# A change to a kernel

A Trainium2 kernel in raw Bass. Each change is traced through the code before it is run; then its result is given, and at the end why.

## The inputs

From the reference program:

~~~python
D_MODEL = 1024
BATCH = 1
SEQ = 512
DEPTH = 2
N_MEM = 256
BLOCK_Q = 128
MIX_WIDTH = D_MODEL
MEM_WIDTH = D_MODEL // 4
MAIN_WIDTH = MIX_WIDTH - MEM_WIDTH
MEM_HEADS = 4
MEM_DIM = MEM_WIDTH // MEM_HEADS
MLA_V = 64
MLA_HEADS = MAIN_WIDTH // MLA_V
MLA_NOPE = 64
MLA_ROPE = 32
MLA_QK = MLA_NOPE + MLA_ROPE
Q_LORA = 384
KV_LORA = 256
ROPE_THETA = 10000.0
MAX_POS_OFFSET = 4096
FOX_DIM = 64
FOX_HEADS = MAIN_WIDTH // FOX_DIM
EPS = 1e-6
N_A = (DEPTH + 1) // 2
N_B = DEPTH // 2
A_IN = Q_LORA + KV_LORA + MLA_ROPE + MEM_WIDTH + MIX_WIDTH
B_IN = 3 * MAIN_WIDTH + FOX_HEADS + MEM_WIDTH + MIX_WIDTH
CHUNK = 64
HGRN_BLOCK = 16
SB_BLOCK = 128
N_EVEN = (DEPTH + 1) // 2
N_ODD = DEPTH // 2
A_HEADS = 4
A_DK = 128
A_DV = 128
A_QK = A_HEADS * A_DK
A_V = A_HEADS * A_DV
B_HEADS = 4
B_HD = 128
B_WIDTH = B_HEADS * B_HD
P_EVEN = 2 * A_QK + 2 * A_V + 3 * B_WIDTH
MIX_EVEN = A_V + B_WIDTH
C_HEADS = 8
C_DQK = 64
C_DV = 128
C_QK = C_HEADS * C_DQK
C_V = C_HEADS * C_DV
def setup_inputs(seed=0):
    out = dict(first_inputs(seed))
    for name, value in second_inputs(seed + 1).items():
        if name != "x":
            out[name + "_2"] = value
    return out
def setup_inputs(seed=0):
    import zlib
    import numpy as np
    out = dict(_drawn_inputs(seed))
    spreads = {}
    factors = {'norm_pre': 2.839,
     'norm_post': 4.898,
     'mem_norm': 8.0,
     'q_norm_a': 6.825,
     'kv_norm_a': 4.431,
     'ada_b_2': 2.892,
     'norm_mix_g_2': 8.0,
     'norm_ffn_g_2': 8.0,
     'hgrn_norm_g_2': 8.0,
     'odd_conv_b_2': 64.0,
     'odd_norm_g_2': 64.0,
     'ffn_conv_b_2': 21.402,
     'final_g_2': 8.195,
     'odd_conv_w_2': 5.505}
    for name, (base, spread) in spreads.items():
        noise = np.random.default_rng([zlib.crc32(name.encode()), seed]).standard_normal(out[name].shape)
        drawn = base * np.exp(spread * noise) if base else spread * noise
        out[name] = jnp.asarray(drawn.astype(out[name].dtype))
    for name, factor in factors.items():
        out[name] = (out[name] * factor).astype(out[name].dtype)
    return out
~~~

## The kernel

This version passes the check below. Parts that the changes do not touch are left out, as marked.

~~~python
from contextlib import ExitStack
import numpy as np
import concourse.bass as bass
from concourse import mybir
P = 128
S = 512
NB = S // P
D = 1024
KT = D // P
M = 256
DEPTH = 2
EPS = 1e-6
HEADS = 12
MEM_HEADS = 4
Q_LORA, KV_LORA, ROPE, NOPE = 384, 256, 32, 64
MLA_SCALE = float(NOPE + ROPE) ** -0.5
HD = 64
# ... lines 18 to 21 left out
HG_HEADS = 4
ML_HEADS = 8
RING = 3
# ... lines 25 to 30 stand in the diff
AX_X = mybir.AxisListType.X
F32 = mybir.dt.float32
# ... lines 33 to 36 left out
WIDE = [S - P * j for j in range(NB)]
OFF = [0, 512, 896, 1152]
PACK = sum(WIDE)
TRI_BANK = [(0, 0), (1, 0), (2, 0), (2, 256)]
VEC_ROWS = {}
# ... lines 42 to 53 left out
SPLIT_AT, _at = {}, 0
# ... lines 55 to 57 left out
    SPLIT_AT[_n] = _at
    _at += _k
C_ID, C_ONE, C_NINCL, C_NONE, C_CAUSAL, C_ROT, C_FREQ = 0, 128, 256, 384, 512, 640, 672
C_COLS = 673
HG_LEVELS = [1, 2, 4, 8, 16, 32, 64]
# ... lines 63 to 70 left out
    half = ROPE // 2
# ... lines 72 to 81 left out
    before = np.where(t <= s, -1e30, 0.0).astype(np.float32)
    return np.concatenate([c, m.reshape(P, -1), before], axis=1)
def weight_plan(a):
    def k8(name, w, lo, hi):
        v = w.rearrange("(t p) n -> p t n", p=P)
        return [(name, v[:, :, c:min(c + CHUNK, hi)], KT, min(CHUNK, hi - c)) for c in range(lo, hi, CHUNK)]
    plan = []
    ada = [("ada", c[1], KT, CHUNK) for l in range(DEPTH) for c in k8("ada", a["ada_w_2"][l], 0, 6 * D)]
    def add(chunks, per=0):
        for n, c in enumerate(chunks):
            plan.append(c)
            for _ in range((n + 1) * per // len(chunks) - n * per // len(chunks)):
                plan.append(ada.pop(0))
# ... lines 95 to 106 left out
    add(k8("in_b.f", w, 3 * MAIN, 3 * MAIN + P) + k8("in_b.v", w, 2 * MAIN, 3 * MAIN)
        + k8("in_b.qm", w, 2316, 2572) + k8("in_b.gate", w, 2572, 3596) + k8("in_b.q", w, 0, MAIN)
# ... lines 109 to 116 stand in the diff
        v = a["ffn_w_out_2"][l].rearrange("(t p) n -> p t n", p=P)
        for lo, hi in FFN_PARTS:
            for x, g in zip(k8(f"ffn{l}.a", w, lo * P, hi * P), k8(f"ffn{l}.g", w, FFN + lo * P, FFN + hi * P)):
                add([x, g], min(len(ada), 1))
            half = (hi - lo) // 2
# ... lines 122 to 133 left out
        self.eng, self.seen = eng, {}
    def wait_ge(self, sem, value):
        if self.seen.get(sem.name, 0) < value:
            self.eng.wait_ge(sem, value)
            self.seen[sem.name] = value
class Chain:
    def __init__(self, eng, sem):
        self.eng, self.sem, self.n = eng, sem, 0
    def step(self, ins):
        ins.then_inc(self.sem, 1)
        self.n += 1
    def settle(self):
        self.eng.wait_ge(self.sem, self.n)
    def link(self, ins):
        self.step(ins)
        self.settle()
def two_block_kernel(nc, a, out):
    plan = weight_plan(a)
    landing = []
    for n, (_, src, kt, _) in enumerate(plan):
        landing.append((landing[n - RING] if n >= RING else 0) + 16 * (kt if len(src.shape) == 4 else 1))
    with ExitStack() as ctx:
        def sb(name, shape, dt=F32):
            return ctx.enter_context(nc.sbuf_tensor(name, shape, dt))
        def sem(name):
            return ctx.enter_context(nc.semaphore(name))
        banks = [ctx.enter_context(nc.psum_tensor(f"bank{n}", [P, S], F32)) for n in range(8)]
        ssq_bank, mod_bank = banks[ROT], banks[ROT + 1]
# ... lines 162 to 186 left out
        def at(name, kb, *shape, dt=F32):
            return nc.alloc_sbuf_tensor_at(name, [P, *shape], dt, offset=base + int(kb * 1024))
# ... lines 189 to 191 left out
        ones = consts[:, C_ONE:C_ONE + P]
# ... lines 193 to 210 left out
        qf, kf = at("qf", 0, HEADS, S), at("kf", 24, HEADS, S)
        v1 = at("v1", 48, NB, MAIN)
        gate = at("gate", 60, KT, S)
        qm = at("qm", 76, 2, S)
        probs = at("probs", 80, 2, PACK)
        probsT = at("probsT", 90, 2, 4, S)
        o1 = at("o1", 0, KT, S)
# ... lines 218 to 220 left out
        frow = at("frow", 24, 6, S)
        hq, hk, pf, va = (at(n, 8 * i, 4, S) for i, n in enumerate(("hq", "hk", "pf", "va")))
        y2 = at("y2", 32, KT, S)
# ... lines 224 to 235 stand in the diff
        hsp = pair("hsp", 36, 60, 12, S)
        a_raw = [at("a_raw0", 84, S + 2), at("a_raw1", 86.5, S + 2)]
# ... lines 238 to 254 left out
        ho = at("ho", 36, KT, S)
        out_n, out_tok = at("out_n", 0, KT, S), at("out_tok", 16, NB, D)
        def vec(name, n=0):
            tile, row, _ = VEC_ROWS[name]
            return vecs[:, tile * P + row + n:tile * P + row + n + 1]
        loaded_x, loaded_m, loaded_masks = sem("loaded_x"), sem("loaded_m"), sem("loaded_masks")
        loaded_c, loaded_p = sem("loaded_constants"), sem("loaded_positions")
# ... lines 262 to 273 stand in the diff
        last_ready = sem("last_block_ready")
        angle_ready, sin_ready = sem("angle_ready"), sem("sin_ready")
# ... lines 276 to 283 stand in the diff
        sq_heads, head_inv, rstd_heads, y_heads = (sem("head_squares"), sem("head_inverse"), sem("head_rstd"),
# ... lines 285 to 289 left out
        qk_conv, qk_silu, qk_pads, pads = sem("qk_conv"), sem("qk_ready"), sem("qk_pads"), sem("conv_pads")
# ... lines 291 to 300 stand in the diff
                base, _, l = name.partition("/")
# ... lines 302 to 307 left out
        block = ctx.enter_context(nc.Block())
# ... lines 309 to 326 stand in the diff
                n = len(chunks)
                name, _, kt, cols = plan[n]
                assert name == stage, (name, stage)
                chunks.append("pe")
                while len(chunks) < len(plan) and plan[len(chunks)][0] == "ada":
                    chunks.append("ada")
                    counts["ada"] += 1
                m = len(released)
                released.append(None)
                pe.wait_ge(wl_ready, m + 1)
                return m, [v[:, m % SPLIT, 0:kt * cols].rearrange("p (t n) -> p t n", t=kt) for v in (wh, wl)]
            def chunk_done(m, part=None):
                released[m] = (filled, len(tiles)) if part is None else (w_part, part)
# ... lines 340 to 354 left out
            def features(key, owner, ws, cols, xs, kts, ready, n=S):
                b = bank(key, owner)
                for k in range(kts):
                    pe.wait_ge(xl_ready, SPLIT_AT[ready] + k + 1)
                    mm = three(b[0:cols.stop - cols.start, 0:n], ws, cols, xs, k, slice(0, n), k == 0, k == kts - 1)
                done(mm)
            def tokens(key, owner, ws, cols, xs, kts, blk, ready):
                b = bank(key, owner)
                pe.wait_ge(xl_ready, SPLIT_AT[ready] + kts)
                for k in range(kts):
                    mm = three(b[:, 0:cols.stop - cols.start], ws, cols, xs, k, slice(blk * P, (blk + 1) * P),
                               k == 0, k == kts - 1, swap=True)
                done(mm)
# ... lines 368 to 384 left out
            def project(stage, nchunks, owner, ready, xs, tok=False, lag=None):
                t = 0
                for _ in range(nchunks):
                    m, ws = chunk(stage)
                    cols = ws[0].shape[2]
                    if tok:
                        for b in range(NB):
                            tokens((stage, t, b), owner, ws, slice(0, cols), xs, KT, b, ready)
                        t += 1
                    elif cols == CHUNK:
                        wide([(stage, t), (stage, t + 1)], owner, ws, xs, KT, ready)
                        t += 2
                    else:
                        features((stage, t), owner, ws, slice(0, cols), xs, KT, ready)
                    chunk_done(m)
                    if lag is not None:
                        ada_sums(lag)
# ... lines 402 to 563 left out
            for s in range(3):
                wait_emptied(pe, ("in_b.v", s, NB - 1))
            pe.wait_ge(frows_moved, 16 * 2 * HEADS)
            attention(1)
            out_first(1)
            ada_sums(0)
# ... lines 570 to 579 stand in the diff
                    for j in range(NB):
                        c = slice(j * P, (j + 1) * P)
# ... lines 582 to 611 stand in the diff
                    eng.matmul(b[:, c], va[:, j, hs], at_d[:, h, c], start=(j == 0), stop=False, skip_group_check=True)
                eng.matmul(b[:, P:2 * P], va[:, 0, hs], at_1[:, h, 0:P], start=False, stop=False, skip_group_check=True)
                eng.matmul(b[:, 3 * P:S], va[:, 2, hs], at_1[:, h, P:2 * P], start=False, stop=False,
                           skip_group_check=True)
# ... lines 616 to 628 stand in the diff
                            mm = eng.matmul(zs[h % 2][j][:, c0:c0 + WIDE[i]], kb[:, h, i * P:(i + 1) * P],
                                            qb[:, h, i * P:S], start=(c0 == 0), stop=(i == NB - 1 or j < 2),
                                            skip_group_check=True)
                    done(mm)
            def stick_later_keys(h):
                pe.wait_ge(soft_masked, h + 1)
                sp = soft[h % 2]
                for j in range(NB):
                    src = sp[:, OFF[j]:OFF[j] + WIDE[j]]
                    nb, c0 = TRI_BANK[j]
                    eng.matmul(zs[h % 2][nb][:, c0:c0 + P], identb[:, :], not_before[:, :], start=False,
                               stop=False, skip_group_check=True)
                    mm = eng.matmul(zs[h % 2][nb][:, c0:c0 + WIDE[j]], nincl, src, start=False, stop=(j == NB - 1),
                                    skip_group_check=True)
                    for i in range(j):
                        nb, c0 = TRI_BANK[i]
                        lo = c0 + (j - i) * P
                        mm = eng.matmul(zs[h % 2][nb][:, lo:lo + WIDE[j]], nones, src, start=False,
# ... lines 647 to 666 stand in the diff
                    k0 = 0
                    for i in range(parts):
                        m, ws = chunk(stage[0])
                        tile_chunk[-1] = tile_chunk[-2] = m
                        kt = ws[0].shape[1]
                        for k in range(kt):
                            pe.wait_ge(xl_ready, SPLIT_AT[ready] + k0 + k + 1)
                            for t, b in enumerate(bs):
                                first, end = k0 + k == 0, (i == parts - 1 and k == kt - 1)
                                for j, (a_, b_) in enumerate(((0, 0), (0, 1), (1, 0))):
                                    mm = eng.matmul(b[:, :], ws[a_][:, k, t * P:(t + 1) * P], xs[b_][:, k0 + k, :],
# ... lines 678 to 737 left out
            def ml_apply(h):
                W = dec[h % 2]
# ... lines 740 to 773 left out
            assert len(chunks) == len(plan)
        def take(eng, key, owner):
# ... lines 776 to 786 stand in the diff
                nk = i + 1 if h < HEADS else 2
                b = take(who, ("t", l, h, i), owner)
# ... lines 789 to 792 left out
                if owner == "act":
                    eng.activation(dst, src, ACT.Copy).then_inc(emptied[owner], 1)
                else:
                    eng.tensor_copy(dst, src).then_inc(emptied[owner], 1)
        @block.sync
        def _(eng):
# ... lines 799 to 819 left out
        def _(eng):
# ... lines 821 to 825 left out
            eng.dma_start(bf[0:HEADS, 0:1], a["b_f"].rearrange("a h -> h a")).then_inc(loaded_p, 16)
            eng.dma_start(bf[0:16, 1:2], a["odd_gate_b_2"].rearrange("a h -> h a")).then_inc(loaded_p, 16)
            eng.dma_start(pos_i[ropes, :], a["positions"][0].partition_broadcast(ROPE)).then_inc(loaded_p, 16)
            def split_weights(upto):
                while used["w"] < min(upto, len(released)):
                    m = used["w"]
                    n = pe_at[m]
                    if m >= SPLIT:
                        act.wait_ge(*released[m - SPLIT])
                    act.wait_ge(landed[n % RING], landing[n])
# ... lines 836 to 845 stand in the diff
                eng.activation(dst, src, ACT.Copy).then_inc(xh_ready, 1)
# ... lines 847 to 917 left out
            def attention(l):
                split_weights(mark[f"att{l}"] + 2)
                for h in range(16 + 1):
                    if h < 16:
                        par = h % 2
                        for i in range(NB):
# ... lines 924 to 930 left out
                            eng.activation(probs[:, par, po:po + n], b[:, 0:n], ACT.Exp, bias=nmx[:, par, i:i + 1],
                                           scale=scale, accum_out=rsum[:, par, i:i + 1]).then_inc(emptied["act"], 1)
# ... lines 933 to 935 left out
            def out_first(l):
# ... lines 937 to 940 left out
                for t in range(KT):
                    split_weights(tile_chunk[index[(stage, t)]] + 2)
                    b = take(act, (stage, t), "act")
                    square(b[:, :])
# ... lines 945 to 951 stand in the diff
            high_normed(tmp_b, xb)
            def log_of(z, rows, sem_out):
                chain.link(eng.activation(rows, z, ACT.Abs))
                chain.link(eng.activation(rows, rows, ACT.Exp, scale=-1.0))
                eng.activation(rows, rows, ACT.Ln, bias=1.0).then_inc(sem_out, 1)
# ... lines 957 to 960 left out
            half_bank = (slice(0, P), slice(0, CHUNK))
            for s in range(3):
                for b in range(NB):
                    empty(("in_b.v", s, b), v1[:, b, CHUNK * s:CHUNK * (s + 1)], part=half_bank)
            for t in range(2):
# ... lines 966 to 971 stand in the diff
                for t in range(6):
                    split_weights(tile_chunk[index[(name, t)]] + 2)
                    b = take(act, (name, t), "act")
                    eng.activation(dst[0:HD, 2 * t, :], b[0:HD, :], ACT.Copy, scale=scale)
                    eng.activation(dst[0:HD, 2 * t + 1, :], b[HD:P, :], ACT.Copy, scale=scale
                                   ).then_inc(emptied["act"], 1)
# ... lines 978 to 992 left out
            for t in range(4):
# ... lines 994 to 996 left out
                eng.activation(hk[:, t, :], b[:, :], ACT.Sigmoid, scale=-1.0).then_inc(emptied["act"], 1)
# ... lines 998 to 1000 left out
            for t in range(4):
                empty(("even.ga", t), y2[:, t, :], ACT.Silu)
            for t in range(4):
# ... lines 1004 to 1040 stand in the diff
                    wait_emptied(act, stage + (t,))
                    square(x[:, t, :])
                root()
            for t in range(KT):
                if t < 4:
                    act.wait_ge(y_heads, t + 1)
                else:
                    wait_emptied(act, ("so", t - 4))
# ... lines 1049 to 1066 left out
                            split_weights(tile_chunk[index[("fa", l, t0)]] + 2)
# ... lines 1068 to 1126 left out
        def _(eng):
# ... lines 1128 to 1192 left out
            def empty(key, out, part=None):
                b = take(dve, key, "dve")
                eng.tensor_copy(out, b[:, :] if part is None else b[part]).then_inc(emptied["dve"], 1)
# ... lines 1196 to 1252 left out
            def attention(l):
                for h in range(16 + 2):
# ... lines 1255 to 1271 left out
                    if h >= 2:
# ... lines 1273 to 1275 left out
                        wait_emptied(dve, (("in_a.gate", "in_b.gate")[l], KT - 1))
                        ins = eng.tensor_tensor(gate[rows, g // 2, :], b[rows, :], gate[rows, g // 2, :], ALU.mult)
                        ins.then_inc(emptied["dve"], 1)
            attention(0)
            def out_first(l):
# ... lines 1281 to 1283 left out
                dve.wait_ge(rstd_ready, used["norm"])
# ... lines 1285 to 1290 stand in the diff
                dve.wait_ge(s_log, 1)
                chain.link(eng.scalar_tensor_tensor(out=lf, in0=z, scalar=0.0, in1=t, op0=ALU.min, op1=ALU.subtract))
# ... lines 1293 to 1297 left out
            eng.tensor_scalar(fr[4], fr[3], -1.0, None, ALU.mult).then_inc(frows_ready, 1)
# ... lines 1299 to 1301 left out
            def modulation(l):
# ... lines 1303 to 1306 left out
                for n, (part, name) in enumerate([(1, "norm_mix_g_2"), (4, "norm_ffn_g_2")]):
# ... lines 1308 to 1310 left out
                    eng.scalar_tensor_tensor(out=gmod[:, 2 * l + n, :], in0=mod[:, c:c + 8], scalar=1.0, in1=g,
                                             op0=ALU.add, op1=ALU.mult).then_inc(mod_ready, 1)
# ... lines 1313 to 1319 left out
            tile, row, _ = VEC_ROWS["hgrn_lb_2"]
# ... lines 1321 to 1323 left out
            chain.link(eng.reciprocal(lbt[:, 2, :], lbt[:, 1, :]))
# ... lines 1325 to 1331 stand in the diff
                        wait_emptied(dve, last + (h,))
                    b = take(dve, key + (h,), "dve")
                    mk = masks[:, n * P:(n + 1) * P].unsqueeze(1).to_broadcast([P, NB, P])
                    eng.copy_predicated(at_d[:, h, :].rearrange("p (b t) -> p b t", b=NB), mk,
                                        b[:, :].rearrange("p (b t) -> p b t", b=NB)).then_inc(emptied["dve"], 1)
# ... lines 1337 to 1339 left out
            def level(n):
                half = 1 << n
                X = hx[n % 2]
                xl, xr = halves(X, half)
                kl, _ = halves(hk, half)
# ... lines 1345 to 1365 stand in the diff
                empty(("lv", n + 1, h), at_2[:, h, :])
            def head_inverse(key, h, rs):
                b = take(dve, (key, h), "dve")
                eng.tensor_scalar(rs, b[:, :], 1.0 / P, EPS, ALU.mult, ALU.add).then_inc(emptied["dve"], 1)
                wait_emptied(dve, (key, h))
                eng.reciprocal(rs, rs).then_inc(head_inv, 1)
            def head_norms(base, count, src, rs, name, gated):
                for h in range(count):
                    dve.wait_ge(rstd_heads, base + h + 1)
# ... lines 1375 to 1386 stand in the diff
                for j in range(3):
                    b = peek(dve, ("z", h, j))
                    n = S if j == 0 else 384
                    c = slice(OFF[j], OFF[j] + n)
# ... lines 1391 to 1396 stand in the diff
                    col = 48 * l + 8 * part + t
                    eng.scalar_tensor_tensor(out=x[:, t, :], in0=b[:, :], scalar=mod[:, col:col + 1],
                                             in1=x[:, t, :], op0=ALU.mult, op1=ALU.add).then_inc(emptied["dve"], 1)
# ... lines 1400 to 1402 left out
            def ffn(l):
                name = f"ffn_conv_w_2/{l}"
                dve.wait_ge(pads, l + 1)
                def convolve(t):
                    i = l * FT + t
                    wait_emptied(dve, ("fa", l, t))
# ... lines 1409 to 1466 left out
            for h in range(ML_HEADS + 1):
                if h < ML_HEADS:
                    dve.wait_ge(dec_masked, h + 1)
                    W = dec[h % 2]
# ... lines 1471 to 1502 left out
        def _(eng):
# ... lines 1504 to 1506 left out
            def low_weights(upto):
                while low_done[0] < min(upto, len(released)):
                    m = low_done[0]
                    n = pe_at[m]
                    w = plan[n][2] * plan[n][3]
                    pool.wait_ge(wh_ready, m + 1)
                    eng.tensor_tensor(wl[:, m % SPLIT, 0:w], ring[:, n % RING, 0:w],
                                      wh[:, m % SPLIT, 0:w].bitcast(F32), ALU.subtract).then_inc(wl_ready, 1)
                    low_done[0] += 1
# ... lines 1516 to 1521 left out
            def attention(l):
                low_weights(mark[f"att{l}"] + 2)
                for h in range(16):
                    par = h % 2
                    pool.wait_ge(rinv_ready, l * 16 + h + 1)
                    for i in range(NB - 1):
                        n = (i + 1) * P if h < HEADS else M
                        po = P * (i * (i + 1) // 2) if h < HEADS else i * M
                        w = probs[:, par, po:po + n]
# ... lines 1531 to 1585 stand in the diff
                    ins = eng.memset(a_raw[n][:, 0:2], 0.0)
# ... lines 1587 to 1614 left out
~~~

## The check

Each version is built for the chip and then run in the instruction-level simulator with its race detector on. The run must end, and the outputs must be finite and agree with the reference within bounds. A version can fail by a data race, a semaphore race, a deadlock, NaN or inf, wrong values, a read of memory that it has not written, or a refusal by the build. The simulator fills memory that was never written with NaN and refuses most reads of bytes that still belong to an earlier tile.

## Change 1, to the kernel above

~~~diff
--- before.py
+++ after.py
@@ -25,6 +25,7 @@
 SPLIT = 2
 CHUNK = 256
 ROT = 6
+POOL_ADDS = 5
 ACC = 2
 ALU = mybir.AluOpType
 ACT = mybir.ActivationFunctionType
@@ -109,8 +110,9 @@
         + k8("in_b.k", w, MAIN, 2 * MAIN), 13)
     add(k8("out_b", a["w_out"][1], 0, D), 3)
     w = a["even_w_in_2"][0]
-    for name, lo in (("qa", 0), ("fa", 512), ("ia", 1024), ("ga", 1536), ("qb", 2048), ("kb", 2560), ("vb", 3072)):
-        add(k8("even." + name, w, lo, lo + 512), 2)
+    for name, lo, per in (("qa", 0, 4), ("fa", 512, 5), ("ia", 1024, 4), ("ga", 1536, 0), ("qb", 2048, 0),
+                          ("kb", 2560, 0), ("vb", 3072, 0)):
+        add(k8("even." + name, w, lo, lo + 512), per)
     add(k8("even_out", a["even_w_out_2"][0], 0, D))
     def ffn(l):
         w = a["ffn_w_in_2"][l]
@@ -224,12 +226,12 @@
         qb, kb, vb = (at(n, 48 + 8 * i, 4, S) for i, n in enumerate(("qb", "kb", "vb")))
         xe = pair("xe", 72, 88, KT, S)
         tmp_e = at("tmp_e", 104, 2, S)
-        pb = at("pb", 72, HG_HEADS, S)
-        hx = [at("hx0", 88, HG_HEADS, S), at("hx1", 80, HG_HEADS, S)]
-        at_d, at_1, at_2 = at("at_d", 96, HG_HEADS, S), at("at_1", 104, HG_HEADS, 256), at("at_2", 16, HG_HEADS, S)
-        soft = [at("soft0", 72, PACK), at("soft1", 77, PACK)]
-        lnb = at("lnb", 82, PACK)
-        stick = [at("stick0", 96, PACK), at("stick1", 101, PACK)]
+        pb = at("pb", 104, HG_HEADS, S)
+        hx = [at("hx0", 112, HG_HEADS, S), at("hx1", 64, HG_HEADS, S)]
+        at_d, at_1, at_2 = at("at_d", 40, HG_HEADS, S), at("at_1", 104, HG_HEADS, 256), at("at_2", 16, HG_HEADS, S)
+        soft = [at("soft0", 16, PACK), at("soft1", 72, PACK)]
+        lnb = at("lnb", 24, PACK)
+        stick = [at("stick0", 77, PACK), at("stick1", 82, PACK)]
         ye = pair("ye", 0, 16, KT, S)
         xf = pair("xf", 0, 16, KT, S)
         tmp_f = at("tmp_f", 32, 2, S)
@@ -262,12 +264,13 @@
         loaded_v = [sem("vectors_by_act"), sem("vectors_by_pool")]
         landed = [sem(f"chunk_landed{n}") for n in range(RING)]
         filled = sem("banks_filled")
-        emptied = {"act": sem("emptied_by_act"), "dve": sem("emptied_by_dve")}
+        emptied = {"act": sem("emptied_by_act"), "dve": sem("emptied_by_dve"),
+                   "scores": sem("scores_emptied_by_act")}
         sq_ready, sq_used = sem("square_ready"), sem("square_summed")
         ssq_taken, var_ready, rstd_ready = sem("ssq_taken"), sem("inverse_ready"), sem("rstd_ready")
         wh_ready, wl_ready, w_part = sem("weights_high_part"), sem("weights_low_part"), sem("chunk_part_used")
         xh_ready, xl_ready, scaled = sem("high_part"), sem("low_part"), sem("normed")
-        x_ready = sem("x_tile_ready")
+        x_ready, x_added = sem("x_tile_ready"), sem("x_added_by_dve")
         ada_done, ada_summed = sem("ada_partial"), sem("ada_summed")
         cs_ready, mod_ready, const_ready = sem("silu_c_ready"), sem("mod_ready"), sem("bf16_constants")
         nmx_ready, rinv_ready, probs_ready = sem("neg_max_ready"), sem("inverse_sum_ready"), sem("probs_ready")
@@ -276,8 +279,8 @@
         kr_ready, rope_done, kf_ready = sem("rotary_key_ready"), sem("rope_done"), sem("keys_ready")
         f_log, frows_ready, frows_moved = sem("forget_log"), sem("forget_rows"), sem("forget_rows_moved")
         frows_set = sem("unit_rows_set")
-        dve_step, act_step, pool_step = sem("dve_step"), sem("act_step"), sem("pool_step")
-        hx_ready, levels_up, hg_ready = sem("level_ready"), sem("level_updated"), sem("decay_ready")
+        dve_step, act_step = sem("dve_step"), sem("act_step")
+        hx_ready, hg_ready = sem("level_ready"), sem("decay_ready")
         lb_diff, lb_exp, lb_ready, hg_set = (sem("lb_difference"), sem("lb_exp"), sem("lb_ready"), sem("hgrn_set"))
         soft_log, soft_ready, soft_masked = sem("softplus_log"), sem("softplus_ready"), sem("softplus_masked")
         stick_sums = sem("stick_sums")
@@ -291,10 +294,10 @@
         post_scaled, mem_normed, cq_normed = sem("post_scaled"), sem("mem_normed"), sem("cq_normed")
         conv_ready, gelu_ready = sem("conv_ready"), sem("gelu_ready")
         stored, out_normed = sem("stored"), sem("out_normed")
-        tiles, index, chunks = [], {}, []
+        tiles, index, chunks, rotation = [], {}, [], []
         released, tile_chunk, mark = [], [], {}
         def wait_emptied(eng, key):
-            owner, nth = tiles[index[key]][1:]
+            _, owner, nth, _ = tiles[index[key]]
             eng.wait_ge(emptied[owner], nth + 1)
         def load_vectors(eng, queue):
             for name, (tile, row, k) in list(VEC_ROWS.items())[queue::2]:
@@ -309,18 +312,26 @@
         @block.tensor
         def _(eng):
             pe = Engine(eng)
-            owned = {"act": 0, "dve": 0}
+            owned = {"act": 0, "dve": 0, "scores": 0}
             counts = {"sq": 0, "ada": 0, "sum": 0, "hn": 0, "part": 0}
             def bank(key, owner):
-                n = len(tiles)
-                if n >= ROT:
-                    _, who, nth = tiles[n - ROT]
+                if len(rotation) >= ROT:
+                    _, who, nth, _ = tiles[rotation[-ROT]]
                     pe.wait_ge(emptied[who], nth + 1)
-                tiles.append((key, owner, owned[owner]))
+                rotation.append(len(tiles))
+                return opened(key, owner, banks[(len(rotation) - 1) % ROT])
+            def side(key, owner, last):
+                if last is None:
+                    pe.wait_ge(ssq_taken, counts["hn"])
+                else:
+                    wait_emptied(pe, last)
+                return opened(key, owner, ssq_bank)
+            def opened(key, owner, b):
+                index[key] = len(tiles)
+                tiles.append((key, owner, owned[owner], b))
                 tile_chunk.append(len(released) - 1)
-                index[key] = n
                 owned[owner] += 1
-                return banks[n % ROT]
+                return b
             def done(ins):
                 ins.then_inc(filled, 1)
             def chunk(stage):
@@ -570,10 +581,6 @@
             for name in ("qa", "fa"):
                 project("even." + name, 2, "act", "x_even", xe, lag=1)
             project("even.ia", 2, "act", "x_even", xe, tok=True, lag=1)
-            for name in ("ga", "qb", "kb"):
-                project("even." + name, 2, "act", "x_even", xe, lag=1)
-            project("even.vb", 2, "act", "x_even", xe, tok=True, lag=1)
-            mark["hgrn"] = len(released)
             def level(name, lhs, rhs):
                 for h in range(HG_HEADS):
                     b = bank(name + (h,), "dve")
@@ -582,30 +589,45 @@
                         mm = eng.matmul(b[:, c], lhs[:, h, c], rhs[:, h, c], start=(j == 0), stop=(j == NB - 1),
                                         skip_group_check=True)
                     done(mm)
-            wait_emptied(pe, ("even.vb", 1, NB - 1))
-            pe.wait_ge(hg_ready, HG_HEADS)
-            level(("diag",), hk, hq)
-            for n in range(len(HG_LEVELS)):
+            def diagonal():
+                pe.wait_ge(hg_ready, HG_HEADS)
+                level(("diag",), hk, hq)
+            def inner(n):
                 pe.wait_ge(hx_ready, n + 1)
                 level(("lv", n), hx[n % 2], hx[n % 2])
-            n = len(HG_LEVELS)
-            pe.wait_ge(hx_ready, n + 1)
-            for h in range(HG_HEADS):
-                b = bank(("lv", n, h), "dve")
-                X = hx[n % 2]
-                eng.matmul(b[:, 0:P], X[:, h, 0:P], X[:, h, P:2 * P], start=True, stop=False, skip_group_check=True)
-                done(eng.matmul(b[:, P:2 * P], X[:, h, 2 * P:3 * P], X[:, h, 3 * P:4 * P], start=False, stop=True,
-                                skip_group_check=True))
-            pe.wait_ge(hx_ready, n + 2)
-            for h in range(HG_HEADS):
-                b = bank(("lv", n + 1, h), "dve")
-                X = hx[(n + 1) % 2]
-                eng.matmul(b[:, 0:M], X[:, h, 0:P], X[:, h, M:S], start=True, stop=False, skip_group_check=True)
-                done(eng.matmul(b[:, M:S], X[:, h, P:2 * P], X[:, h, M:S], start=False, stop=True,
-                                skip_group_check=True))
+            def outer(n):
+                pe.wait_ge(hx_ready, n + 1)
+                for h in range(HG_HEADS):
+                    b = bank(("lv", n, h), "dve")
+                    X = hx[n % 2]
+                    if n == len(HG_LEVELS):
+                        pairs = [(slice(0, P), 0, slice(P, 2 * P)), (slice(2 * P, 3 * P), P, slice(3 * P, S))]
+                    else:
+                        pairs = [(slice(0, P), 0, slice(M, S)), (slice(P, 2 * P), M, slice(M, S))]
+                    for i, (keys, at_col, toks) in enumerate(pairs):
+                        mm = eng.matmul(b[:, at_col:at_col + toks.stop - toks.start], X[:, h, keys], X[:, h, toks],
+                                        start=(i == 0), stop=(i == 1), skip_group_check=True)
+                    done(mm)
+            steps = [(diagonal,)] + [(inner, n) for n in range(len(HG_LEVELS))]
+            steps += [(outer, len(HG_LEVELS)), (outer, len(HG_LEVELS) + 1)]
+            for name in ("ga", "qb", "kb"):
+                for c in range(2):
+                    m, ws = chunk("even." + name)
+                    for t in range(2):
+                        features(("even." + name, 2 * c + t), "act", ws, slice(t * P, (t + 1) * P), xe, KT, "x_even")
+                        if t == 1:
+                            chunk_done(m)
+                        if steps and (name, c, t) != ("ga", 0, 0):
+                            step = steps.pop(0)
+                            step[0](*step[1:])
+            assert not steps
+            m, ws = chunk("even.vb")
+            for blk in range(NB):
+                tokens(("even.vb", 0, blk), "act", ws, slice(0, CHUNK), xe, KT, blk, "x_even")
+            chunk_done(m)
             for h in range(HG_HEADS):
                 b = bank(("ho", h), "act")
-                wait_emptied(pe, ("lv", n + 1, h))
+                wait_emptied(pe, ("lv", len(HG_LEVELS) + 1, h))
                 hs = slice(h * P, (h + 1) * P)
                 for j in range(NB):
                     c = slice(j * P, (j + 1) * P)
@@ -616,13 +638,10 @@
                 eng.matmul(b[:, M:S], va[:, 0, hs], at_2[:, h, 0:M], start=False, stop=False, skip_group_check=True)
                 done(eng.matmul(b[:, M:S], va[:, 1, hs], at_2[:, h, M:S], start=False, stop=True,
                                 skip_group_check=True))
-            for h in range(HG_HEADS):
-                b = bank(("hs", h), "dve")
-                pe.wait_ge(sq_heads, h + 1)
-                done(eng.matmul(b[:, :], ones, hq[:, h, :], start=True, stop=True))
             def stick_scores(h):
+                wait_emptied(pe, ("even.kb", 3))
                 for j in range(3):
-                    zs[h % 2][j] = bank(("z", h, j), "act")
+                    zs[h % 2][j] = bank(("z", h, j), "scores")
                     for i in range(j, NB):
                         nb, c0 = TRI_BANK[i]
                         if nb == j:
@@ -647,20 +666,38 @@
                                         stop=(j == NB - 1), skip_group_check=True)
                 mm.then_inc(stick_sums, 1)
             def stick_apply(h):
-                b = bank(("so", h), "act")
+                b = side(("so", h), "act", ("so", h - 1) if h else ("hs", HG_HEADS - 1))
                 wait_emptied(pe, ("z", h, 2))
                 for j in range(NB):
                     mm = eng.matmul(b[:, j * P:S], vb[:, j, h * P:(h + 1) * P],
                                     stick[h % 2][:, OFF[j]:OFF[j] + WIDE[j]], start=(j == 0), stop=(j == NB - 1))
                 done(mm)
+            def head_squares(h):
+                b = side(("hs", h), "dve", ("hs", h - 1) if h else None)
+                pe.wait_ge(sq_heads, h + 1)
+                done(eng.matmul(b[:, :], ones, hq[:, h, :], start=True, stop=True))
             zs = [[None] * 3 for _ in range(2)]
-            for h in range(5):
-                if h < 4:
-                    stick_scores(h)
-                if h >= 1:
-                    stick_apply(h - 1)
-                if h < 4:
-                    stick_later_keys(h)
+            stick_scores(0)
+            m, ws = chunk("even.vb")
+            for blk in range(NB):
+                if blk == NB - 1:
+                    stick_later_keys(0)
+                    head_squares(0)
+                tokens(("even.vb", 1, blk), "act", ws, slice(0, CHUNK), xe, KT, blk, "x_even")
+            chunk_done(m)
+            mark["hgrn"] = len(released)
+            for h in range(1, HG_HEADS):
+                head_squares(h)
+            stick_scores(1)
+            wait_emptied(pe, ("even.vb", 1, NB - 1))
+            stick_apply(0)
+            stick_scores(2)
+            stick_later_keys(1)
+            stick_scores(3)
+            stick_apply(1)
+            for h in (2, 3):
+                stick_later_keys(h)
+                stick_apply(h)
             def out_second(stage, parts, xs, ready, last=True):
                 for c in range(4):
                     bs = [bank(stage + (2 * c + t,), "dve") for t in range(2)]
@@ -776,11 +813,11 @@
             n = index[key]
             assert tiles[n][1] == owner
             eng.wait_ge(filled, n + 1)
-            return banks[n % ROT]
+            return tiles[n][3]
         def peek(eng, key):
             n = index[key]
             eng.wait_ge(filled, n + 1)
-            return banks[n % ROT]
+            return tiles[n][3]
         def transposed(eng, who, l, h, odd, owner):
             par = h % 2
             for i in range(odd, NB, 2):
@@ -836,10 +873,10 @@
                     w = plan[n][2] * plan[n][3]
                     eng.activation(wh[:, m % SPLIT, 0:w], ring[:, n % RING, 0:w], ACT.Copy).then_inc(wh_ready, 1)
                     used["w"] += 1
-            def empty(key, out, func=ACT.Copy, part=None, **kw):
+            def empty(key, out, func=ACT.Copy, part=None, owner="act", **kw):
                 split_weights(tile_chunk[index[key]] + 2)
-                b = take(act, key, "act")
-                eng.activation(out, b[:, :] if part is None else b[part], func, **kw).then_inc(emptied["act"], 1)
+                b = take(act, key, owner)
+                eng.activation(out, b[:, :] if part is None else b[part], func, **kw).then_inc(emptied[owner], 1)
             def high(src, dst, sem_in=None, value=0):
                 if sem_in is not None:
                     act.wait_ge(sem_in, value)
@@ -945,7 +982,10 @@
                     eng.activation(o1[:, t, :], b[:, :], ACT.Copy).then_inc(emptied["act"], 1)
                 root()
                 for t in range(KT):
-                    act.wait_ge(x_ready, l * KT + t + 1)
+                    if t < POOL_ADDS:
+                        act.wait_ge(x_ready, l * POOL_ADDS + t + 1)
+                    else:
+                        act.wait_ge(x_added, l * (KT - POOL_ADDS) + t - POOL_ADDS + 1)
                     square(x[:, t, :])
                 root()
             out_first(0)
@@ -966,6 +1006,12 @@
                 empty(("in_b.qm", t), qm[:, t, :])
             for t in range(KT):
                 empty(("in_b.gate", t), gate[:, t, :], ACT.Silu)
+                if t == 2:
+                    act.wait_ge(frows_set, 2)
+                    act.wait_ge(frows_ready, 1)
+                    for h in range(HEADS):
+                        eng.dma_start(qf[HD:HD + 1, h, :], frow[h:h + 1, 3, :]).then_inc(frows_moved, 16)
+                        eng.dma_start(kf[HD + 1:HD + 2, h, :], frow[h:h + 1, 4, :]).then_inc(frows_moved, 16)
             for name, dst, scale in (("in_b.q", qf, HD ** -0.5), ("in_b.k", kf, 1.0)):
                 if dst is kf:
                     act.wait_ge(frows_moved, 16 * 2 * HEADS)
@@ -1004,37 +1050,47 @@
                 empty(("even.qb", t), qb[:, t, :], scale=float(P) ** -0.5)
             for t in range(4):
                 empty(("even.kb", t), kb[:, t, :])
-            for s in range(2):
-                for b in range(NB):
-                    empty(("even.vb", s, b), vb[:, b, CHUNK * s:CHUNK * (s + 1)], part=half_bank)
-            split_weights(mark["hgrn"] + 2)
+            for b in range(NB):
+                empty(("even.vb", 0, b), vb[:, b, 0:CHUNK], part=half_bank)
             for h in range(HG_HEADS):
                 b = take(act, ("ho", h), "act")
                 eng.activation(hq[:, h, :], b[:, :], ACT.Square).then_inc(sq_heads, 1)
                 eng.activation(hk[:, h, :], b[:, :], ACT.Copy).then_inc(emptied["act"], 1)
+            def stick_logs(h):
+                if h >= 1:
+                    act.wait_ge(soft_ready, h)
+                for j in range(3):
+                    b = peek(act, ("z", h, j))
+                    n = S if j == 0 else 384
+                    chain.step(eng.activation(lnb[:, OFF[j]:OFF[j] + n], b[:, 0:n], ACT.Abs))
+                chain.settle()
+                chain.link(eng.activation(lnb[:], lnb[:], ACT.Exp, scale=-1.0))
+                eng.activation(lnb[:], lnb[:], ACT.Ln, bias=1.0).then_inc(soft_log, 1)
+            def stick_weights(h):
+                act.wait_ge(stick_sums, h + 1)
+                for j in range(3):
+                    n = S if j == 0 else 384
+                    empty(("z", h, j), stick[h % 2][:, OFF[j]:OFF[j] + n], ACT.Exp, (slice(0, P), slice(0, n)), "scores")
+            def stick_out(h):
+                empty(("so", h), y2[:, 4 + h, :])
+            stick_logs(0)
+            for b in range(NB):
+                if b == NB - 1:
+                    stick_weights(0)
+                empty(("even.vb", 1, b), vb[:, b, CHUNK:2 * CHUNK], part=half_bank)
+            split_weights(mark["hgrn"] + 2)
+            stick_logs(1)
+            stick_out(0)
+            stick_logs(2)
             for h in range(HG_HEADS):
                 act.wait_ge(head_inv, h + 1)
                 eng.activation(hx[0][:, h, :], hx[0][:, h, :], ACT.Sqrt).then_inc(rstd_heads, 1)
-            for h in range(5):
-                if h < 4:
-                    if h >= 1:
-                        act.wait_ge(soft_ready, h)
-                    for j in range(3):
-                        b = peek(act, ("z", h, j))
-                        n = S if j == 0 else 384
-                        chain.step(eng.activation(lnb[:, OFF[j]:OFF[j] + n], b[:, 0:n], ACT.Abs))
-                    chain.settle()
-                    chain.link(eng.activation(lnb[:], lnb[:], ACT.Exp, scale=-1.0))
-                    eng.activation(lnb[:], lnb[:], ACT.Ln, bias=1.0).then_inc(soft_log, 1)
-                    act.wait_ge(stick_sums, h + 1)
-                    if h >= 2:
-                        peek(act, ("so", h - 2))
-                    for j in range(3):
-                        n = S if j == 0 else 384
-                        empty(("z", h, j), stick[h % 2][:, OFF[j]:OFF[j] + n], ACT.Exp,
-                              part=(slice(0, P), slice(0, n)))
-                if h >= 1:
-                    empty(("so", h - 1), y2[:, 4 + h - 1, :])
+            stick_weights(1)
+            stick_logs(3)
+            stick_out(1)
+            for h in (2, 3):
+                stick_weights(h)
+                stick_out(h)
             def out_second(*stage):
                 for t in range(KT):
                     split_weights(tile_chunk[index[stage + (t,)]] + 2)
@@ -1285,6 +1341,9 @@
                 for t in range(KT):
                     eng.scalar_tensor_tensor(out=o1[:, t, :], in0=o1[:, t, :], scalar=vec("norm_post", KT * l + t),
                                              in1=rstd[:, :], op0=ALU.mult, op1=ALU.mult).then_inc(post_scaled, 1)
+                for t in range(POOL_ADDS, KT):
+                    dve.wait_ge(post_scaled, l * KT + t + 1)
+                    eng.tensor_tensor(x[:, t, :], x[:, t, :], o1[:, t, :], ALU.add).then_inc(x_added, 1)
             out_first(0)
             normed_split([vec("norm_pre", KT + t) for t in range(KT)], tmp_b, xb)
             def log_sigmoid(z, t, lf, s_log):
@@ -1325,7 +1384,7 @@
             chain.link(eng.tensor_tensor(lbt[:, 2, :], lbt[:, 1, :], lbt[:, 2, :], ALU.mult))
             chain.link(eng.tensor_tensor(lbt[:, 2, :], lbt[:, 2, :], lbt[:, 2, :], ALU.subtract))
             eng.tensor_scalar(lbt[:, 3, :], lbt[:, 2, :], -1.0, 1.0, ALU.mult, ALU.add).then_inc(lb_ready, 1)
-            ada_steps(14)
+            ada_steps(13)
             def masked(key, n, last=None):
                 for h in range(HG_HEADS):
                     if last is not None:
@@ -1345,21 +1404,34 @@
                 _, qr = halves(hq, half)
                 pbl, _ = halves(pb, half)
                 _, pfr = halves(pf, half)
-                dve.wait_ge(levels_up, n)
                 if n >= 2:
                     peek(dve, ("lv", n - 2, HG_HEADS - 1))
                 chain.step(eng.tensor_tensor(xl, kl, pbl, ALU.mult))
                 eng.tensor_tensor(xr, qr, pfr, ALU.mult).then_inc(hx_ready, 1)
+            def double(n):
+                half = 1 << n
+                u = pf[:].rearrange("p h (n two m) -> p (h n) two m", two=2, m=half)
+                v = pb[:].rearrange("p h (n two m) -> p (h n) two m", two=2, m=half)
+                shape = [P, HG_HEADS * S // (2 * half), half]
+                chain.settle()
+                dve.wait_ge(hx_ready, n + 1)
+                chain.link(eng.tensor_tensor(v[:, :, 0, :], v[:, :, 0, :], u[:, :, 1, half - 1:half].to_broadcast(shape),
+                                             ALU.mult))
+                chain.link(eng.tensor_tensor(u[:, :, 1, :], u[:, :, 1, :], u[:, :, 0, half - 1:half].to_broadcast(shape),
+                                             ALU.mult))
             dve.wait_ge(hg_ready, HG_HEADS)
             dve.wait_ge(hg_set, 2)
             wait_emptied(dve, ("even.qa", 3))
             level(0)
             masked(("diag",), 0)
             for n in range(len(HG_LEVELS)):
+                double(n)
                 level(n + 1)
                 masked(("lv", n), n + 1, ("lv", n - 1) if n else ("diag",))
             n = len(HG_LEVELS)
+            double(n)
             level(n + 1)
+            dve.wait_ge(hx_ready, n + 2)
             for h in range(HG_HEADS):
                 empty(("lv", n, h), at_1[:, h, :], (slice(0, P), slice(0, 256)))
             for h in range(HG_HEADS):
@@ -1375,12 +1447,7 @@
                     chain.link(eng.scalar_tensor_tensor(out=src[:, h, :], in0=src[:, h, :], scalar=vec(name, h),
                                                         in1=rs[h], op0=ALU.mult, op1=ALU.mult))
                     eng.tensor_tensor(gated[:, h, :], gated[:, h, :], src[:, h, :], ALU.mult).then_inc(y_heads, 1)
-            for h in range(HG_HEADS):
-                wait_emptied(dve, ("ho", h))
-            for h in range(HG_HEADS):
-                head_inverse("hs", h, hx[0][:, h, :])
-            head_norms(0, HG_HEADS, hk, [hx[0][:, h, :] for h in range(HG_HEADS)], "hgrn_norm_g_2", y2)
-            for h in range(4):
+            def softplus(h):
                 dve.wait_ge(soft_log, h + 1)
                 if h >= 2:
                     dve.wait_ge(stick_sums, h - 1)
@@ -1391,6 +1458,13 @@
                     ins = eng.scalar_tensor_tensor(out=soft[h % 2][:, c], in0=b[:, 0:n], scalar=0.0, in1=lnb[:, c],
                                                    op0=ALU.max, op1=ALU.add)
                 ins.then_inc(soft_ready, 1)
+            softplus(0)
+            for h in range(HG_HEADS):
+                head_inverse("hs", h, hx[0][:, h, :])
+            softplus(1)
+            softplus(2)
+            head_norms(0, HG_HEADS, hk, [hx[0][:, h, :] for h in range(HG_HEADS)], "hgrn_norm_g_2", y2)
+            softplus(3)
             def out_second(stage, l, part):
                 for t in range(KT):
                     b = take(dve, stage + (t,), "dve")
@@ -1531,55 +1605,39 @@
                         eng.tensor_scalar(w, w, rinv[:, par, i:i + 1], None, ALU.mult).then_inc(probs_ready, 1)
             def add_x(l):
                 low_weights(tile_chunk[index[(("out_a", "out_b")[l], KT - 1)]] + 2)
-                for t in range(KT):
+                for t in range(POOL_ADDS):
                     pool.wait_ge(post_scaled, l * KT + t + 1)
                     eng.tensor_tensor(x[:, t, :], x[:, t, :], o1[:, t, :], ALU.add).then_inc(x_ready, 1)
             attention(0)
             add_x(0)
-            pool.wait_ge(xl_ready, SPLIT_AT["x_b"] + KT)
+            low_weights(tile_chunk[index[("in_b.v", 0, 0)]] + 2)
+            pool.wait_ge(wl_ready, low_done[0])
             eng.memset(qf[HD:HD + 2, :, :], 1.0).then_inc(frows_set, 1)
             eng.memset(kf[HD:HD + 2, :, :], 1.0).then_inc(frows_set, 1)
             pool.wait_ge(frows_set, 2)
-            low_weights(tile_chunk[index[("in_b.qm", 0)]] + 2)
-            pool.wait_ge(frows_ready, 1)
-            for h in range(HEADS):
-                eng.dma_start(qf[HD:HD + 1, h, :], frow[h:h + 1, 3, :]).then_inc(frows_moved, 16)
-                eng.dma_start(kf[HD + 1:HD + 2, h, :], frow[h:h + 1, 4, :]).then_inc(frows_moved, 16)
             attention(1)
             add_x(1)
+            low_weights(mark["att1"] + 6)
+            pool.wait_ge(xl_ready, SPLIT_AT["x_even"] + KT)
+            eng.memset(pb[:, :, :], 1.0).then_inc(hg_set, 1)
+            eng.memset(at_d[:, :, :], 0.0).then_inc(hg_set, 1)
             pool.wait_ge(lb_ready, 1)
             for h in range(HG_HEADS):
                 low_weights(tile_chunk[index[("even.fa", h)]] + 2)
                 wait_emptied(pool, ("even.fa", h))
                 eng.tensor_scalar(pf[:, h, :], pf[:, h, :], lbt[:, 3, h:h + 1], lbt[:, 2, h:h + 1], ALU.mult, ALU.add)
                 eng.tensor_scalar(hk[:, h, :], hk[:, h, :], lbt[:, 3, h:h + 1], None, ALU.mult).then_inc(hg_ready, 1)
-            low_weights(mark["hgrn"] + 2)
-            peek(pool, ("even.vb", 1, NB - 1))
-            eng.memset(pb[:, :, :], 1.0).then_inc(hg_set, 1)
-            eng.memset(at_d[:, :, :], 0.0).then_inc(hg_set, 1)
-            pool.wait_ge(hg_ready, HG_HEADS)
-            pool.wait_ge(hg_set, 2)
-            for n in range(8):
-                half = 1 << n
-                u = pf[:].rearrange("p h (n two m) -> p (h n) two m", two=2, m=half)
-                v = pb[:].rearrange("p h (n two m) -> p (h n) two m", two=2, m=half)
-                pool.wait_ge(hx_ready, n + 1)
-                shape = [P, HG_HEADS * S // (2 * half), half]
-                eng.tensor_tensor(v[:, :, 0, :], v[:, :, 0, :], u[:, :, 1, half - 1:half].to_broadcast(shape),
-                                  ALU.mult).then_inc(pool_step, 1)
-                pool.wait_ge(pool_step, n + 1)
-                eng.tensor_tensor(u[:, :, 1, :], u[:, :, 1, :], u[:, :, 0, half - 1:half].to_broadcast(shape),
-                                  ALU.mult).then_inc(levels_up, 1)
-                pool.wait_ge(levels_up, n + 1)
             def triangle(v, op, last):
                 for j in range(NB):
                     d = v[:, OFF[j]:OFF[j] + P]
                     ins = eng.affine_select(out=d, in_=d, compare_op=op, fill=0.0, base=0, pattern=[[1, P]],
                                             channel_multiplier=-1)
                 ins.then_inc(last, 1)
+            low_weights(mark["hgrn"] + 1)
             for h in range(4):
                 pool.wait_ge(soft_ready, h + 1)
                 triangle(soft[h % 2], ALU.is_gt, soft_masked)
+                low_weights(mark["hgrn"] + 2)
             def zero_pads(first):
                 pool.wait_ge(scaled, first)
                 for n in range(2):
~~~

### Trace

Step 1. Hunks in order.
- Constants: POOL_ADDS = 5. Plan: ada chunks follow qa, fa and ia (4 + 5 + 4 = 13) instead of all seven names (14).
- Layout: pb, hx0, hx1, at_d, soft0, soft1, lnb, stick0, stick1 move.
- Semaphores: emptied["scores"] and x_added are new; levels_up and pool_step go.
- PE: a bank() over `rotation`, side() on ssq_bank, tiles with a fourth field; decay levels are interleaved with ga, qb, kb; the vb chunks and stick breaking are reordered.
- take/peek return tiles[n][3]; empty gains owner.
- ACT: x waits split, forget-row DMAs moved in, vb/stick order rewritten.
- DVE: adds for t = 5..7, ada_steps(13), double(n), softplus(h) reordered.
- Pool: fewer adds, new memset places, doubling removed, low_weights counts changed.

Step 2. x adds. Pool raises x_ready 5 times per layer; ACT waits `l * POOL_ADDS + t + 1` for t < 5: layer 1, t = 4 gives 10, the total. DVE raises x_added 3 times per layer; t = 7, layer 1 gives 3 + 7 - 5 + 1 = 6. Each DVE add waits post_scaled for its own tile. The counts agree.

Step 3. Layout in KiB from `base`. A [4, S] fp32 tile is 8, a [KT, S] tile 16, PACK = 1280 words is 5.
hq 0-8, hk 8-16, pf 16-24, va 24-32, y2 32-48, qb 48-56, kb 56-64, vb 64-72, xe 72-88 and 88-104, tmp_e 104-108.
New: pb 104-112, hx0 112-120, hx1 64-72 (on vb), at_d 40-48 (on y2 4..7), at_1 104-108 (on pb), at_2 16-24 (on pf), soft0 16-21 (on at_2), soft1 72-77 (on xe), lnb 24-29 (on va), stick0 77-82 and stick1 82-87 (on xe). The total of SBUF cannot be formed, as several allocations are left out.

Step 4. Doubling on DVE. Does double(n) overwrite what level(n) still reads? It starts with `chain.settle()` and `dve.wait_ge(hx_ready, n + 1)`, and both updates are linked. Level(n + 1) then reads settled pb and pf. hx[(n + 1) % 2] is rewritten only after `peek(dve, ("lv", n - 2, HG_HEADS - 1))`, with n here the new level. First trip: level 0, double 0, level 1; last: double 7, level 8, then `dve.wait_ge(hx_ready, n + 2)` = 9 before at_1 covers pb. Nine rises match nine levels.

Step 5. PE steps. There are 1 + 7 + 2 = 10 steps and 12 feature tiles less the first, so 11 places; `assert not steps` holds, and the last step falls at kb (1, 0). hx1 is last read by outer(7). ACT writes vb first at ("even.vb", 0, 0), whose filled count comes later in PE order; MATMULs complete in program order, per the Trainium skill's TensorE page. That overlap is closed.

Step 6. at_d, lnb and soft0. The at_d memset waits `SPLIT_AT["x_even"] + KT`, so tmp_e beneath pb is spent too. stick_out(0) writes y2[:, 4] after ("so", 0), behind all ho matmuls. lnb is written after peek of ("z", 0, 0), also behind ho, so va is spent. soft0 follows soft_log 1 and so ho's read of at_2. These stand.

Step 7. Can the stick start hang? PE: z(0), then vb half 1 for blk 0, 1, 2, then stick_later_keys(0), which waits soft_masked 1. ACT: stick_logs(0) raises soft_log; DVE softplus(0) raises soft_ready; Pool first runs `low_weights(mark["hgrn"] + 1)`. With V = mark, this needs wh_ready V + 1. ACT splits that chunk at `empty(("even.vb", 1, 0))`, since tile_chunk is V - 1 and + 2 gives V + 1; its slot needs chunk V - 2, the first vb chunk, done. Pool proceeds, and nothing waits in a ring.

Step 8. xe liveness. Who last reads xe? `tokens(("even.vb", 1, blk), "act", ws, slice(0, CHUNK), xe, KT, blk, "x_even")` with blk = 3. It reads columns 384..511 of every k. It is issued after `stick_later_keys(0)`, inside `if blk == NB - 1:`.
Who writes 77-82? ACT's stick_weights(0), placed at `if b == NB - 1`, before the empty of vb block 3. Its waits are `act.wait_ge(stick_sums, h + 1)` = 1 and the filled counts of z(0, j). stick_sums 1 is raised by the last matmul of stick_later_keys(0), ahead of token block 3.
In bytes, xe high tile k covers 72 + 2k to 74 + 2k. Tile k = 2 is 76-78, its columns 384..511 at 77.5-78; k = 3 has them at 79.5-80, k = 4 at 81.5-82. The scores write 77-79 (j = 0), 79-80.5 (j = 1) and 80.5-82 (j = 2). All three cover bytes that block 3 needs.

Step 9. Is there an order that saves it? Rotation holds z0, z1, z2, vb1.0, vb1.1, vb1.2, so vb1.3 waits on rotation[-6] = z(0, 0), owner "scores", count 1. head_squares(0) uses side() and adds no rotation entry; its waits are ssq_taken and sq_heads. So PE reads block 3 after ACT's j = 0 write: k = 2 is certainly replaced by exponentials, in an ordered way. The j = 1 and j = 2 writes have no order against PE's reads of k = 3 and k = 4: PE waits scores 1, not 2 or 3, and ACT waits for vb1.3 only after stick_weights(0). The engines run freely here, so this is a race between ACT writes and PE reads.

Step 10. Could the pair hold 2-byte elements and end before 77? pair("hsp", 36, 60, 12, S) is spaced exactly 12 * 512 * 4 bytes = 24 KiB, ye by 16, xe by 16, and wh is bitcast to F32. Four-byte parts are what the printed lines show, though the body of pair is left out.

Step 11. The rest. soft1 (72-77) is written after soft_log 2, which needs z(1, j), behind all vb tokens. stick1 (82-87) comes later still. The last ada sum with lag 1 against ada_steps(13) rests on lines left out.

Step 12. Weighing. stick0 laid over live xe gives both wrong vb values and an unordered ACT write against PE reads. The race detector reports the unordered pair during the run, before any output is compared, so the forecast is a data race, with wrong values next.

Verdict before the run: it fails with a data race (chance of passing: 6 in 100).

### Result

The version read memory that it had not written, or went out of bounds.

~~~text
RuntimeError: Attempt to read data for sbuf tensor xeh_96 (id: 76) accessed memory that's potentially conflicting with
  - stick0_108 (line 190, 
~~~

## Trying a fix

Step 8 found this: the message's `xeh_96` (id: 76) is the high half of `xe`, at 72-88, and `stick0_108` (its line 190, then cut) lies at 77-82. `stick0` needs bytes already spent at `stick_weights(0)`: 104-109, under `at_1` and `pb`. `stick1` and `soft1` are written later.

~~~diff
--- before.py
+++ after.py
@@ -232,5 +232,5 @@
         soft = [at("soft0", 16, PACK), at("soft1", 72, PACK)]
         lnb = at("lnb", 24, PACK)
-        stick = [at("stick0", 77, PACK), at("stick1", 82, PACK)]
+        stick = [at("stick0", 104, PACK), at("stick1", 82, PACK)]
         ye = pair("ye", 0, 16, KT, S)
         xf = pair("xf", 0, 16, KT, S)
~~~

The first `stick0` write waits for `stick_sums` 1, which PE raises after every ho matmul has read `at_1`; those matmuls follow the last level, so `pb` is spent too. `hx0` starts at 112, beyond 109, and no total grows. The bank order is unchanged, so no wait cycle is added. The risk is a left-out tile at 104-109, or a second fault that the first one hid. A pass is more likely than not. Chance of passing: 77 in 100.

The patched version passed the check.

The run confirms that the kernel passes with `stick0` at 104-109, and so that no left-out tile or second fault stands in the way there under this check. The patch cures the fault: it adds no wait and gives up neither an overlap of work nor a part of the change. That `xe` has its high half at 72-88 is read from the pair's printed offsets, as its body is left out. The patched version was not run on a chip.

## Why change 1 failed

The deciding rule is the check's own: most reads of bytes taken over by another tile are refused, this one among them, even where a semaphore orders the write before the read. Before the change `wait_emptied(pe, ("even.vb", 1, NB - 1))` stood ahead of the levels and of stick breaking, so xe was spent before either stick tile was written. A chip would be harmed: the waits in the code make the k = 2 overwrite certain, so block 3 of vb's second half would be computed in part from exponentials (not run).

The trace in hindsight. Steps 8 and 9 found the real cause with the right bytes. Step 12 went wrong: "The race detector reports the unordered pair during the run, before any output is compared". It compared the race only with wrong values and passed over the checker's ownership rule, which the check states outright.

Step 9 had already shown the k = 2 overwrite to be "in an ordered way", through `pe.wait_ge(emptied[who], nth + 1)`. That read comes before those of k = 3 and k = 4 in `for k in range(kts):`, so the refusal is met first whatever the timing of the other two writes. The forecast should have been this refusal, a read of bytes that belong to another tile, and not a data race.

The unordered writes for j = 1 and j = 2 were a second aspect of the same overlap. The patched version does not have it, since neither stick tile is written on xe before its last read. The recounts of ten steps, eleven places and nine hx_ready rises hold.

To carry over. When a tile is laid over an operand still being read and moved work interleaves the two, list every read that is not ordered before the new tile's first write. If a semaphore orders the write before such a read, expect this simulator's refusal of another tile's bytes, ahead of any unordered pair met later.
